# A change to a kernel

A Trainium2 kernel in raw Bass. Each change is traced through the code before it is run; then its result is given, and at the end why.

## The inputs

From the reference program:

~~~python
D_MODEL = 1024
BATCH = 1
SEQ = 256
DEPTH = 2
GRID_W = 64
CTX_LEN = 256
N_MIXERS = 3
D_FF = 2816
N_MOD = 9
EPS = 1e-6
SSD_D_INNER = 2 * D_MODEL
SSD_HEAD_DIM = 64
SSD_N_HEADS = SSD_D_INNER // SSD_HEAD_DIM
SSD_N_GROUPS = 4
SSD_D_STATE = 128
SSD_CONV_W = 5
SSD_CHUNK = 128
SSD_GN = SSD_N_GROUPS * SSD_D_STATE
SSD_CONV_DIM = SSD_D_INNER + 2 * SSD_GN
SSD_IN_DIM = SSD_D_INNER + SSD_CONV_DIM + 2 * SSD_N_HEADS
POOL_WINDOWS = (2, 4, 8, 16)
POOL_GROUPS = 4
POOL_GROUP_DIM = D_MODEL // POOL_GROUPS
HY_ORDER = 2
HY_SHORT_W = 3
HY_EMB_DIM = 33
HY_BANDS = (HY_EMB_DIM - 1) // 2
HY_FILTER_HIDDEN = 64
HY_MAX_DECAY = math.log(1e-2) / 0.3
HY_MIN_DECAY = math.log(1e-2) / 1.5
D_MIX = D_MODEL
HEAD_DIM = 64
N_Q_HEADS = 8
N_KV_HEADS = 2
GQA_GROUP = N_Q_HEADS // N_KV_HEADS
D_ATTN = N_Q_HEADS * HEAD_DIM
D_KV = N_KV_HEADS * HEAD_DIM
WINDOW = 128
ATT_BLOCK = 128
N_BUCKETS = 32
MAX_DISTANCE = 128
D_CONV = D_MIX // 4
CONV_WIDTH = 3
D_SGU = D_MIX // 4
SGU_GROUPS = 4
def setup_inputs(seed=0):
    out = dict(first_inputs(seed))
    for name, value in second_inputs(seed + 1).items():
        if name != "x":
            out[name + "_2"] = value
    return out
def setup_inputs(seed=0):
    import zlib
    import numpy as np
    out = dict(_drawn_inputs(seed))
    spreads = {}
    factors = {'ctx': 3.204,
     'ssd_conv_b': 5.695,
     'ssd_d': 4.73,
     'ssd_norm_g': 3.448,
     'pool_b': 6.861,
     'norm1_g_2': 5.423,
     'norm2_g_2': 8.0,
     'q_norm_g_2': 8.0,
     'k_norm_g_2': 8.0,
     'attn_sink_2': 7.869,
     'sgu_b_2': 8.0,
     'out_norm_g_2': 6.158}
    for name, (base, spread) in spreads.items():
        noise = np.random.default_rng([zlib.crc32(name.encode()), seed]).standard_normal(out[name].shape)
        drawn = base * np.exp(spread * noise) if base else spread * noise
        out[name] = __import__('jax').numpy.asarray(drawn.astype(out[name].dtype))
    for name, factor in factors.items():
        out[name] = (out[name] * factor).astype(out[name].dtype)
    return out
~~~

## The kernel

This version passes the check below. Parts that the changes do not touch are left out, as marked.

~~~python
from contextlib import ExitStack
import concourse.bass as bass
from concourse import mybir
F32 = mybir.dt.float32
F32R = mybir.dt.float32r
U32 = mybir.dt.uint32
ACT = mybir.ActivationFunctionType
ALU = mybir.AluOpType
AX_X = mybir.AxisListType.X
P = 128
D = 1024
KB = D // P
T = 256
TT = T // P
# ... lines 15 to 22 left out
D_INNER = H * HD
XB = D_INNER // P
CONV_W = 5
Q = 128
NCH = T // Q
HEADS, DH, KV = 8, 64, 2
BUCKETS, MAX_DIST, WINDOW = 32, 128, 128
# ... lines 30 to 36 stand in the diff
BASE, _n = {}, 0
for _name, _count in STAGES:
    BASE[_name] = _n
    _n += _count
def consumed(stage, i):
    return BASE[stage] + i + 1
ADA = [("ada_w", 0, 3, 6, 0, 2), ("ada_w", 1, 0, 6, 0, 0), ("ada_w", 1, 6, 3, 0, 0), ("w_ada2", 0, 0, 6, 2, 0), ("w_ada2", 1, 0, 6, 2, 0)]
# ... lines 44 to 52 left out
for _name, _count in [("c", 8), ("c_ctx", 8), ("c2", 8), ("ada_b0", 72), ("ada_b1", 72), ("norm_g", 48),
                      ("conv_w", 120), ("conv_b", 24), ("ssd_ng", 16), ("ssd_d", 16), ("dt_bias", 1), ("a_log", 1),
                      ("pool_b", 8), ("pool_scale", 8), ("final_g", 8), ("ada_b2_0", 48), ("ada_b2_1", 48),
                      ("n1g", 16), ("n2g", 16), ("qg", 2), ("kg", 2), ("conv_w2", 12), ("out_g", 16)]:
    COLS[_name] = (_at, _count)
    _at += _count
# ... lines 59 to 64 stand in the diff
        starts = {}
        def sb(name, shape, dt=F32):
            starts[name] = -(-nc.sbuf_base // 32) * 32
            return ctx.enter_context(nc.sbuf_tensor(name, shape, dt))
        def sem(name):
            return ctx.enter_context(nc.semaphore(name))
# ... lines 71 to 78 left out
        ident = sb("ident", [P, P])
# ... lines 80 to 95 left out
        thr = sb("thr", [P, 2, TOPK])
# ... lines 97 to 106 left out
        psum = ctx.enter_context(nc.psum_tensor("psum", [P, 8, 512], F32))
        def at(off, *dims):
            n = 1
            for d in dims:
                n *= d
            assert off + n <= AREA, (off, dims)
            v = arena[:, off:off + n]
            if len(dims) == 1:
                return v
            names = "abcde"[:len(dims)]
            return v.rearrange(f"p ({' '.join(names)}) -> p {' '.join(names)}",
                               **{k: d for k, d in zip(names, dims)})
# ... lines 119 to 122 left out
        aring = at(2048, ADA_RING, 2, D)
        asum = at(14336, 8, D)
        asum2 = at(22528, 3, D)
        arow = at(14336, 3, D)[0:2]
# ... lines 127 to 160 left out
        AO = 3072
        proj = at(AO, 16, T)
        merged = at(AO + 4096, 8, T)
        kd = at(AO + 6144, KV, T)
        rs5 = at(AO + 6656, 5, T)
        vtok = at(AO + 7936, TT, P)
        prob = at(AO + 8192, HEADS, T)
        probT = at(AO + 10240, HEADS, 2, P)
        small = at(AO + 12288, 8, HEADS)
        zpad = at(AO + 12352, 2, T + 2)
        cacc = at(AO + 12868, 2, T)
        vc = at(AO + 13380, 2, T)
        vrs = at(AO + 13892, 2, T)
        vntok = at(AO + 14404, TT, T)
# ... lines 175 to 188 stand in the diff
        topv = at(PO, 16, TOPK)
        topf = at(PO + 256, 16, TOPK)
        dtop = at(PO + 512, 16, TOPK)
        bestv = at(PO + 768, PH, TOPK)
        posf = at(PO + 896, PICKS)
        isum = at(PO + 1024, PICKS)
        jrem = at(PO + 1152, PICKS)
        e1 = at(PO + 1280, PICKS)
        e2 = at(PO + 1408, PICKS)
# ... lines 198 to 205 stand in the diff
        posi = sb("posi", [P, PICKS], U32)
        eidx = sb("eidx", [P, TT, PICKS], U32)
        ge = sq[:, :, :].rearrange("p a b -> p (a b)")
        tmp = hT[:, :, :].rearrange("p a b -> p (a b)")
        cols_in = sem("cols_in")
        x_in = sem("x_in")
# ... lines 212 to 317 left out
        h2t_done = sem("h2t_done")
        h2t_ready = sem("h2t_ready")
        keys_in = sem("keys_in")
        keys_done = sem("keys_done")
        score_ready = sem("score_ready")
        gsub_ready = sem("gsub_ready")
# ... lines 324 to 333 stand in the diff
        def modcol(m, i):
            return m[:, 8 * i:8 * i + 8]
        NORMS = [
            (xT, col("norm_g", 0, 8), modcol(mod0, 0), modcol(mod0, 1), (x_in, 16), 1),
            (hT, col("norm_g", 0, 8), modcol(mod0c, 0), modcol(mod0c, 1), (h_in_sem, 16), 1),
            (hT, col("norm_g", 8, 8), modcol(mod0c, 3), modcol(mod0c, 4), (h_ready, 1), 3),
# ... lines 340 to 358 left out
        def bank(b, off=0, n=512):
            return psum[:, b, off:off + n]
# ... lines 361 to 373 left out
        def _(sp):
# ... lines 375 to 388 left out
            def load_ffn(n, l, f):
                gate_w, up_w, down_w = (rows_of(A[k][l, f]) for k in ("ffn_w_gate", "ffn_w_up", "ffn_w_down"))
# ... lines 391 to 394 left out
                load(down_w[:, 0:2, :], 2, D)
                load(gate_w[:, :, 512:768], KB, 256)
                load(up_w[:, :, 512:768], KB, 256)
                load(down_w[:, 2:4, :], 2, D)
                name, layer, group, count, _, _ = ADA[n]
                ada = rows_of(A[name][layer])
# ... lines 401 to 405 left out
                first = loaded[0]
                with sp.Fori(0, (FFN_ITERS - 3) // 2, 1) as it:
                    for j in range(6):
                        slot = (first + j) % RING
                        sp.wait_ge(weights_consumed, it * 6 + (first + j - RING + 1))
                        if j % 3 < 2:
                            src = (gate_w, up_w)[j % 3][:, :, bass.ds(it * 512 + 256 * (3 + j // 3), 256)]
                            dst = wring[:, slot, :].rearrange("p (a b) -> p a b", a=KB)
                        else:
                            src = down_w[:, bass.ds(it * 4 + 2 * (2 + j // 3), 2), :]
                            dst = wring[:, slot, :].rearrange("p (a b) -> p a b", a=2)
                        sp.dma_start(dst, src).then_inc(weights_in[slot], 16)
                        for a in {0: (0,), 1: (1,), 2: (2,), 5: (3, 4, 5)}.get(j, ()):
                            if a >= count:
                                continue
# ... lines 421 to 425 left out
                            sp.dma_start(aring[:, a % ADA_RING], ada[:, bass.ds(it * 2, 2), (group + a) * D:(group + a + 1) * D]) \
                                .then_inc(ada_in[a], 16)
                loaded[0] += 6 * ((FFN_ITERS - 3) // 2)
                load(down_w[:, 2 * FFN_ITERS - 2:2 * FFN_ITERS, :], 2, D)
            sp.dma_start(cols[:], A["cols"]).then_inc(cols_in, 16)
            for group in range(3):
                for i in range(4):
                    load(rows_of(A["ada_w"][0])[:, 2 * i:2 * i + 2, group * D:(group + 1) * D], 2, D)
            load_ffn(0, 0, 0)
            load_ffn(1, 0, 0)
            w_ssd = rows_of(A["ssd_w_in"])
# ... lines 437 to 442 left out
            load_columns(A["ssd_w_out"], 8, 128)
            load_ffn(2, 0, 1)
            load_ffn(3, 1, 0)
            load(A["pool_w"].rearrange("g (k p) n -> p (g k) n", p=P), 8, 256)
            load_ffn(4, 1, 1)
            for l in range(2):
                for i in W_IN_ORDER:
                    load(rows_of(A["w_in2"][l])[:, :, 256 * i:256 * i + 256], KB, 256)
                load_columns(A["w_out2"][l], 4)
                if l == 0:
                    sp.wait_ge(mods_ready, 7)
                else:
                    sp.wait_ge(ytok_ready, 2)
                sp.dma_start(keys, A[f"keys{l}"]).then_inc(keys_in, 16)
                load_columns(A["peer_wq"][l], 8)
            sp.wait_ge(x_ready, stop or 11)
            sp.dma_start(A["out"], xT[:]).then_inc(out_stored, 16)
            sp.wait_ge(out_stored, 16)
        @block.tensor
        def _(pe):
# ... lines 463 to 468 left out
            def mm(out, lhsT, rhs, start, stop, shared=False):
                return nc.tensor.matmul(out, lhsT, rhs, start=start, stop=stop, skip_group_check=shared)
# ... lines 471 to 500 left out
            def ffn(n):
# ... lines 502 to 509 left out
                def half(t, out, it=0):
# ... lines 511 to 517 left out
                def down(t, s, first, last, it=0):
# ... lines 519 to 694 left out
            for g in range(4):
                for b in range(2):
                    for k in range(2):
                        ins = mm(bank(g, b * T, T), w[:, g, k, b * P:(b + 1) * P], pooled[:, 2 * g + k, :], k == 0, k == 1)
# ... lines 699 to 703 left out
            for l in range(2):
                norm_sums(9 + 2 * l)
                if l == 0:
                    pe.wait_ge(boh_in, 16)
                    pe.wait_ge(relx_in, 16)
                    mm(psum[0:HEADS, 6, 0:BSTEP], relx[0:BUCKETS + 1, :], boh[0:BUCKETS + 1, :], True, True) \
# ... lines 710 to 720 left out
                for b in range(5):
                    ins = mm(bank(4 + b // 2, (b % 2) * T, T), bones[:], sq[:, b, :], True, True)
# ... lines 723 to 725 left out
                for b in range(2):
                    ins = mm(bank(7, b * T, T), bones[:], proj[:, 14 + b, :], True, True)
                ins.then_inc(vsum_done, 1)
                pe.wait_ge(qkstd_ready, l + 1)
                for t in range(TT):
# ... lines 731 to 734 left out
                for b in range(2):
                    ins = mm(bank(4, b * T, T), bones[:], vsq[:, b, :], True, True)
# ... lines 737 to 739 left out
                for t in range(TT):
# ... lines 741 to 748 left out
                for t in range(TT):
                    for g in range(4):
                        out = psum[64 * (g % 2):64 * (g % 2) + 64, 6, t * T + (g // 2) * P:t * T + (g // 2 + 1) * P]
                        mm(out, vntok[:, t, g * DH:(g + 1) * DH], sgw[:, l, g, :], True, False)
                        ins = mm(out, ones[0:1, 0:DH], rowp[0:1, l, g, :], False, True)
# ... lines 754 to 758 left out
                for n in range(TT):
# ... lines 760 to 763 left out
                    for h in range(HEADS):
                        out = bank(place(h) // 2, (place(h) % 2) * T + lo, T - lo)
                        part = slice(64 * (h % 2), 64 * (h % 2) + 64)
                        mm(out, flip[:], bias_t[:, h, lo:T], True, False)
                        ins = mm(out, proj[part, h // 2, n * P:(n + 1) * P],
# ... lines 769 to 780 left out
                    for h in range(HEADS):
                        out = psum[64 * (h % 2):64 * (h % 2) + 64, 4, (h // 2) * P:(h // 2 + 1) * P]
                        for s in range(lo // P, 2):
                            ins = mm(out, vtok[:, n - 1 + s, (h // 4) * DH:(h // 4 + 1) * DH], probT[:, place(h), s, :],
# ... lines 785 to 788 left out
                for k in range(8):
                    g = 0 if k < 4 else 1 + (k - 4) // 2
                    ins = mm(bank(5 + g // 2, (g % 2) * T, T), ones[:], sq[:, k, :], k in (0, 4, 6), k in (3, 5, 7))
# ... lines 792 to 797 left out
                for t in range(TT):
# ... lines 799 to 801 left out
                def key_products(m):
# ... lines 803 to 806 left out
                    for a in range(4 * m, 4 * m + 4):
                        ins = mm(bank(4 + m, (a % 4) * P, P), qT[:, a, 0:P], keys[:, a, :], True, True)
                    ins.then_inc(keys_done, 1)
                for i in range(8):
                    project("wq", i, 8, wq_evicted, 8 * l, u, KB, 256)
                    if i in (2, 4, 6):
                        key_products((i - 2) // 2)
                key_products(3)
                for a in range(16):
                    ins = mm(bank(a // 4, (a % 4) * P, P), qT[:, a, P:T], keys[:, a, :], True, True)
# ... lines 817 to 822 stand in the diff
                    ins.then_inc(yt_done, 1)
        @block.scalar
        def _(act):
            def f(out, in_, fn, **kw):
                return nc.scalar.activation(out, in_, fn, **kw)
            act.dma_start(xT[:], A["xT"]).then_inc(x_in, 16)
            act.dma_start(hT[:], A["hT"]).then_inc(h_in_sem, 16)
            act.dma_start(rowp[:], A["sgu_b"]).then_inc(rows_in, 16)
            act.dma_start(sink[:], A["sink"].unsqueeze(0).to_broadcast([P, 2, HEADS])).then_inc(rows_in, 16)
# ... lines 832 to 835 left out
            f(exp_a[:], cols[0:64, COLS["a_log"][0]:COLS["a_log"][0] + 1], ACT.Exp).then_inc(act_step, 1)
            def norm(n):
# ... lines 838 to 844 left out
                f(std[:], bank(7, 0, T), ACT.Sqrt, scale=1.0 / D, bias=eps[:, 0:1]).then_inc(std_ready, 1)
                if n == FINAL:
                    return
                for k in range(KB):
                    act.wait_ge(un_ready, u_done(n) + k + 1)
                    f(u[:, k, :], u[:, k, :], ACT.Identity, bias=shift[:, k:k + 1]).then_inc(u_ready, 1)
                if n in FFN_NORM:
                    for k in range(0, KB, 2):
                        act.wait_ge(u_ready, u_done(n) + k + 2)
                        f(u_hi[:, k:k + 2, :], u[:, k:k + 2, :], ACT.Identity).then_inc(u_high, 1)
            def high(n, t, it=0):
# ... lines 856 to 861 left out
                f(whigh[:, t % HIGH_RING, :], wring[:, i % RING, :], ACT.Identity).then_inc(w_high, 1)
            def norm_ffn(m, n):
# ... lines 864 to 875 left out
                def high_hidden(i, it=0):
                    act.wait_ge(hid_full, it * 2 + (base + i + 1))
                    f(hid_hi[:, i % 2, :], hid[:, i % 2, :], ACT.Identity).then_inc(hid_high, 1)
# ... lines 879 to 890 left out
                with act.Fori(0, (FFN_ITERS - 3) // 2, 1) as it:
# ... lines 892 to 900 left out
            def decays(lat):
                act.wait_ge(diff_ready, lat + 1)
                f(diff[:], diff[:], ACT.Exp).then_inc(decay_ready, 1)
                f(eal[:], bank(6, 384, 128).rearrange("p (a b) -> p a b", a=NCH), ACT.Exp).then_inc(decay_ready, 1)
            def ssd_project(lat):
# ... lines 906 to 911 left out
                f(dt64[:, 0, :], psum[0:64, banks[0], 0:T], ACT.Identity, bias=cols[0:64, COLS["dt_bias"][0]:COLS["dt_bias"][0] + 1]) \
# ... lines 913 to 917 left out
                for i in range(nconv):
# ... lines 919 to 922 left out
                    f(raw[:, t % 3, :, 2:2 + T], bank(banks[(1 + i) % len(banks)]).rearrange("p (a b) -> p a b", a=2), ACT.Identity) \
                        .then_inc(proj_evicted, 1)
                    if i == 0:
                        act.wait_ge(negabs_ready, lat + 1)
                        f(dtw[:, 0, :], dtw[:, 0, :], ACT.Exp).then_inc(expabs_ready, 1)
# ... lines 928 to 941 left out
            for b in range(NCH * (H // 4) * 2):
# ... lines 943 to 946 left out
                f(eoff[:, b % 3, :], bank(BC_BANK[b % 3]), ACT.Exp).then_inc(expbc_ready, 1)
                f(decay[:, b % 3, :], decay[:, b % 3, :], ACT.Exp).then_inc(expseg_ready, 1)
# ... lines 949 to 951 left out
            f(grstd, psum[:, 0:2, :].rearrange("p a (b c) -> p (a b) c", b=2), ACT.Sqrt, scale=1.0 / 512, bias=eps[:, 0:1]) \
# ... lines 953 to 958 left out
            for l in range(2):
# ... lines 960 to 962 left out
                for p, i in enumerate(W_IN_ORDER):
                    act.wait_ge(weights_consumed, consumed(f"w_in{l}", p))
                    f(proj[:, 2 * i:2 * i + 2, :], bank(p % 4).rearrange("p (a b) -> p a b", a=2), ACT.Identity) \
# ... lines 966 to 969 left out
                    if p == 3:
                        act.wait_ge(qkms_ready, l + 1)
                        f(rs5.rearrange("p a b -> p (a b)"), psum[:, 4:7, :].rearrange("p a b -> p (a b)")[:, 0:5 * T], ACT.Sqrt,
                          scale=1.0 / DH, bias=eps[:, 0:1]).then_inc(qkstd_ready, 1)
# ... lines 974 to 976 left out
                    if p == 5:
                        act.wait_ge(vvar_done, l + 1)
                        f(vrs, bank(4).rearrange("p (a b) -> p a b", a=2), ACT.Sqrt, scale=1.0 / DH, bias=eps[:, 0:1]) \
                            .then_inc(vstd_ready, 1)
                for n in range(TT):
# ... lines 982 to 986 left out
                    for h in range(HEADS):
                        f(prob[:, h, lo:T], bank(h // 2, (h % 2) * T + lo, T - lo), ACT.Exp,
                          bias=small[:, 1, h:h + 1], accum_out=small[:, 2, h:h + 1])
                    f(small[:, 3, :], small[:, 3, :], ACT.Exp).then_inc(pexp_ready, 1)
# ... lines 991 to 994 left out
                f(ors[:, 0, :], bank(5, 0, T), ACT.Sqrt, scale=1.0 / 512, bias=eps[:, 0:1])
                f(ors[:, 1, :], bank(5, T, T), ACT.Sqrt, scale=1.0 / 256, bias=eps[:, 0:1])
                f(ors[:, 2, :], bank(6, 0, T), ACT.Sqrt, scale=1.0 / 256, bias=eps[:, 0:1]).then_inc(ostd_ready, 1)
                norm(10 + 2 * l)
                def scores(m):
                    act.wait_ge(keys_done, 5 * l + m + 1)
                    f(score[0][:, 4 * m:4 * m + 4, :], bank(4 + m).rearrange("p (a b) -> p a b", a=4), ACT.Identity).then_inc(score_ready, 1)
                for i in range(8):
                    act.wait_ge(weights_consumed, consumed(f"wq{l}", i))
                    f(qT[:, 2 * i:2 * i + 2, :], bank(i % 4).rearrange("p (a b) -> p a b", a=2), ACT.Identity) \
                        .then_inc(wq_evicted, 1)
                    if i in (2, 4, 6):
                        scores((i - 2) // 2)
# ... lines 1008 to 1019 stand in the diff
            v = nc.vector
            def tick(ins):
                ins.then_inc(dve_step, 1)
                steps[0] += 1
                return ins
            def settle():
                dve.wait_ge(dve_step, steps[0])
            def tt(out, a, b, op):
                return v.tensor_tensor(out, a, b, op)
            def stt(out, a, s, b, op0, op1):
                return v.scalar_tensor_tensor(out=out, in0=a, scalar=s, in1=b, op0=op0, op1=op1)
            def ts(out, a, s1, s2=None, op0=ALU.mult, op1=None):
                return v.tensor_scalar(out, a, s1, s2, op0, op1) if op1 is not None else v.tensor_scalar(out, a, s1, None, op0)
# ... lines 1033 to 1037 left out
            v.memset(gsum[0:1, 0, 1:2], 0.0).then_inc(ada_step, ADA_FREE)
            def mods_first(groups, n):
                for g in groups:
                    dve.wait_ge(weights_consumed, consumed("ada0", 4 * g + 3))
                    v.tensor_copy(arow[:, g, :], psum[0:2, 2 * g:2 * g + 2, :].rearrange("p a b -> p (a b)")).then_inc(arow_ready, 1)
# ... lines 1043 to 1045 left out
                tick(tt(mod0[:, lo:hi], ps[:, lo:hi, 0], col("ada_b0", lo, hi - lo), ALU.add))
                tt(mod0c[:, lo:hi], ps[:, lo:hi, 1], col("ada_b0", lo, hi - lo), ALU.add).then_inc(mods_ready, 1)
            def mods(n):
# ... lines 1049 to 1051 left out
                if also:
                    tick(tt(mod0c[:, KB * group:KB * (group + also)], bank(ADA_BANK[n], KB * count, KB * also), col(b, KB * group, KB * also), ALU.add))
                tt(out[:, KB * group:KB * (group + count)], bank(ADA_BANK[n], 0, KB * count), col(b, KB * group, KB * count), ALU.add) \
                    .then_inc(mods_ready, 1)
            def norm(n):
                src, g, _, scale, (ready, value), mods_count = NORMS[n]
                dve.wait_ge(ready, value)
                if n == FINAL:
# ... lines 1060 to 1063 left out
                    for k in range(KB):
                        ins = stt(xT[:, k, :], xT[:, k, :], col("final_g", k), rstd[:], ALU.mult, ALU.mult)
# ... lines 1066 to 1068 left out
                tick(stt(gscale[:, n, :], scale, 1.0, g, ALU.add, ALU.mult))
# ... lines 1070 to 1074 left out
                for k in range(KB):
                    stt(u[:, k, :], src[:, k, :], gscale[:, n, k:k + 1], rstd[:], ALU.mult, ALU.mult).then_inc(un_ready, 1)
# ... lines 1077 to 1087 left out
            def ffn(n):
# ... lines 1089 to 1099 left out
                tick(ts(hgate[:, n, :], FFN_GATE[n], 0.5))
# ... lines 1101 to 1119 left out
                def condition(t, it):
                    dve.wait_ge(ada_in[t], it * 16 + 16 * (slot_uses[t] + 1))
                    for k in range(2):
                        for which in range(1 + (t < also)):
# ... lines 1124 to 1126 left out
                            stt(dst, aring[:, t % ADA_RING, k, :], cpair[:, k, (1 if which else vec):(1 if which else vec) + 1], dst,
                                ALU.mult, ALU.add).then_inc(ada_step, 1)
                with dve.Fori(0, ADA_TURNS, 1) as it:
                    dve.wait_ge(ada_step, it * ADA_STEPS[n] + ADA_BASE[n])
                    v.tensor_copy(cpair[:], silu_c[:, bass.ds(it * 2, 2), :]).then_inc(cpair_set, 1)
# ... lines 1132 to 1143 left out
                for d in range(KB):
                    ins = stt(dst[:, d, :], bank(d // 2, (d % 2) * T, T), hgate[:, n, d:d + 1], dst[:, d, :], ALU.mult, ALU.add)
# ... lines 1146 to 1161 left out
            def softplus(lat):
# ... lines 1163 to 1167 left out
                stt(e, val, -1.0, val, ALU.mult, ALU.min).then_inc(negabs_ready, 1)
# ... lines 1169 to 1189 left out
                ts(a, dt, exp_a[:, 0:1], -1.0, ALU.mult, ALU.mult).then_inc(dt_ready, 1)
# ... lines 1191 to 1246 left out
            def states(k, d, c, dst, src, first):
# ... lines 1248 to 1258 left out
                else:
                    tt(dst, dst, psum_state, ALU.add).then_inc(state_added, 1)
# ... lines 1261 to 1399 left out
            def tables():
                dve.wait_ge(brow_done, 1)
                v.tensor_copy(brow[0:HEADS, :], psum[0:HEADS, 6, 0:BSTEP]).then_inc(brow_ready, 1)
# ... lines 1403 to 1424 left out
            def attend(l):
                def short_conv():
# ... lines 1427 to 1430 left out
                    for k in range(3):
                        for b in range(2):
# ... lines 1433 to 1435 left out
                            else:
                                ins = stt(cacc[:, b, :], zpad[:, b, k:k + T], w, cacc[:, b, :], ALU.mult, ALU.add)
# ... lines 1438 to 1441 left out
                tick(ts(gq8, col("qg", l), DH ** -0.5))
# ... lines 1443 to 1446 left out
                for b in range(5):
                    ins = stt(proj[:, b, :], proj[:, b, :], gq8 if b < 4 else col("kg", l), rs5[:, b, :], ALU.mult, ALU.mult)
                tick(ins)
                settle()
                for kv in range(KV):
                    for half in range(2):
                        ins = v.tensor_copy(kd[64 * half:64 * half + 64, kv, :], proj[64 * kv:64 * kv + 64, 4, :])
# ... lines 1454 to 1457 left out
                stt(vc, bank(7).rearrange("p (a b) -> p a b", a=2), -1.0 / DH, proj[:, 14:16, :], ALU.mult, ALU.add) \
# ... lines 1459 to 1466 left out
                for t in range(TT):
# ... lines 1468 to 1472 left out
                for n in range(TT):
# ... lines 1474 to 1476 left out
                    logits = psum[:, 0:4, :].rearrange("p a (b s) -> p (a b) s", b=2)[:, :, lo:T]
# ... lines 1478 to 1481 left out
                    tick(ts(nm, mx, -1.0))
                    settle()
                    tt(es, sink[:, l, :], nm, ALU.add).then_inc(nmax_ready, 1)
# ... lines 1485 to 1487 left out
                    tick(tt(den, rsum, es, ALU.add))
# ... lines 1489 to 1495 left out
                    v.tensor_copy(probT[:, :, s0:2, :].rearrange("p h s q -> p h (s q)"),
                                  psum[:, 4:8, :].rearrange("p a (b s) -> p (a b) s", b=2)[:, :, lo:T]).then_inc(probT_ready, 1)
                    dve.wait_ge(pv_done, r + 1)
                    v.tensor_copy(merged[:, 0:4, n * P:(n + 1) * P], bank(4).rearrange("p (a b) -> p a b", a=4)).then_inc(pv_evicted, 1)
                v.memset(gsum[:, 0, :], 0.0).then_inc(heads_ready, 1)
# ... lines 1501 to 1504 left out
                for k in range(8):
                    g = 0 if k < 4 else 1 + (k - 4) // 2
                    ins = stt(merged[:, k, :], merged[:, k, :], col("out_g", 8 * l + k), ors[:, g, :], ALU.mult, ALU.mult)
                ins.then_inc(merged_ready, 1)
                for i in range(4):
                    dve.wait_ge(weights_consumed, consumed(f"w_out{l}", i))
                    for b in range(2):
                        k = 2 * i + b
                        ins = stt(xT[:, k, :], bank(i, b * T, T), mod2[:, l, 16 + k:17 + k], xT[:, k, :], ALU.mult, ALU.add)
                ins.then_inc(x_ready, 1)
            def candidates(t, lo, hi):
                top16(topv, topi, score[t], rep, lo, hi)
                tick(v.tensor_copy(topf[:, lo:hi, :], topi[:, lo:hi, :]))
                heads = slice(lo // 2, hi // 2)
                tv = topv.rearrange("p (h two) k -> p h two k", two=2)[:, heads]
                shape = [P, (hi - lo) // 2, TOPK, TOPK]
                tick(tt(cand[:, heads], tv[:, :, 0, :].unsqueeze(3).to_broadcast(shape),
                        tv[:, :, 1, :].unsqueeze(2).to_broadcast(shape), ALU.add))
                settle()
                tick(v.tensor_copy(dtop[:, lo:hi, 0:1], topf[:, lo:hi, 0:1]))
                tick(tt(dtop[:, lo:hi, 1:], topf[:, lo:hi, 1:], topf[:, lo:hi, 0:TOPK - 1], ALU.subtract))
                settle()
            def best_pairs(lo, hi):
                top16(bestv, posi[:].rearrange("p (h k) -> p h k", h=PH), cand.rearrange("p h a b -> p h (a b)"), rep2, lo, hi)
            def experts(t, lo, hi):
                n = hi - lo
                picks = slice(lo * TOPK, hi * TOPK)
                tick(v.tensor_copy(posf[:, picks], posi[:, picks]))
                settle()
                geb = ge.rearrange("p (a m) -> p a m", m=TOPK)[:, picks]
                ge4 = ge.rearrange("p (h k m) -> p h k m", h=PH, k=TOPK)[:, lo:hi]
                tmpb = tmp.rearrange("p (a m) -> p a m", m=TOPK)[:, picks]
                tmp4 = tmp.rearrange("p (h k m) -> p h k m", h=PH, k=TOPK)[:, lo:hi]
                dt4 = dtop.rearrange("p (h two) m -> p h two m", two=2)[:, lo:hi]
                for half, (where, found) in enumerate(((posf, e1), (jrem, e2))):
                    tick(tt(geb, where[:, picks].unsqueeze(2).to_broadcast([P, n * TOPK, TOPK]),
                            thr[:, half:half + 1, :].to_broadcast([P, n * TOPK, TOPK]), ALU.is_ge))
                    settle()
                    if half == 0:
                        tick(v.tensor_reduce(isum[:, picks], geb, AX_X, ALU.add))
                    tick(tt(tmp4, ge4, dt4[:, :, half, :].unsqueeze(2).to_broadcast([P, n, TOPK, TOPK]), ALU.mult))
                    settle()
                    tick(v.tensor_reduce(found[:, picks], tmpb, AX_X, ALU.add))
                    if half == 0:
                        tick(stt(jrem[:, picks], isum[:, picks], -float(TOPK), posf[:, picks], ALU.mult, ALU.add))
                    settle()
                tick(stt(e1[:, picks], e1[:, picks], float(KEYS), e2[:, picks], ALU.mult, ALU.add))
                settle()
                ins = v.tensor_copy(eidx[:, t, picks], e1[:, picks])
                if hi == PH:
                    ins.then_inc(eidx_ready, 1)
                else:
                    tick(ins)
                    settle()
            def gate_exponents():
                tt(gsub, bestv, bestv[:, :, 0:1].to_broadcast([P, PH, TOPK]), ALU.subtract).then_inc(gsub_ready, 1)
            def gates(l, t):
                dve.wait_ge(gexp_ready, 2 * l + t + 1)
                tick(v.tensor_reduce(gsum[:, 0, :], gsub, AX_X, ALU.add))
                settle()
                tick(v.reciprocal(gsum[:, 1, :], gsum[:, 0, :]))
                settle()
# ... lines 1567 to 1601 stand in the diff
                    tables()
                attend(l)
                norm(10 + 2 * l)
                dve.wait_ge(h2t_done, l + 1)
                v.tensor_copy(h2tok.rearrange("p a b -> p (a b)"), psum[:, 4:8, :].rearrange("p a b -> p (a b)")).then_inc(h2t_ready, 1)
                for m in range(4):
                    dve.wait_ge(score_ready, 5 * l + m + 1)
                    candidates(0, 4 * m, 4 * m + 4)
                    best_pairs(2 * m, 2 * m + 2)
                    if m % 2:
# ... lines 1612 to 1628 stand in the diff
                        ins = stt(xT[:, k, t * P:(t + 1) * P], bank(2 * t + k // 4, (k % 4) * P, P), mod2[:, l, 40 + k:41 + k],
                                  xT[:, k, t * P:(t + 1) * P], ALU.mult, ALU.add)
                ins.then_inc(x_ready, 1)
        @block.gpsimd
        def _(pool):
            g = nc.gpsimd
# ... lines 1635 to 1640 left out
            for m, start, op, base, step, mult in ((ident, 0.0, ALU.not_equal, 0, -1, 1), (flip, 0.0, ALU.not_equal, 1 - P, 1, 1),
# ... lines 1642 to 1645 left out
            for i, (step, base) in enumerate(((TOPK, 0), (1, -TOPK))):
                each(g.iota(thr[:, i, :], pattern=[[step, TOPK]], base=base, channel_multiplier=0,
# ... lines 1648 to 1665 left out
            pool.dma_start(rcnt, A["rcnt"].unsqueeze(0).to_broadcast([P, 4, T])).then_inc(rcnt_in, 16)
            pool.wait_ge(mods_ready, 6)
            clear_sums(4)
            pool.wait_ge(x_ready, 7)
            pool.dma_start(sgw, A["sgu_w"]).then_inc(sgw_in, 16)
            pool.dma_start(boh[0:BUCKETS + 1, :], A["bias_onehot"]).then_inc(boh_in, 16)
            pool.dma_start(relx[0:BUCKETS + 1, :], A["rel_bias"]).then_inc(relx_in, 16)
            pool.wait_ge(brow_ready, 1)
# ... lines 1674 to 1692 stand in the diff
    from concourse.bass_utils import run_bass_kernel_spmd as run
    I = {k: np.asarray(v) for k, v in inputs.items()}
    def column(a):
        return np.ascontiguousarray(a).reshape(-1, P).T
    def pad64(a):
        return np.concatenate([a.reshape(64, 1), np.zeros((64, 1), np.float32)])
    parts = {
        "c": column(I["c"]), "c_ctx": column(I["c_ctx"]), "c2": column(I["c_2"]),
        "ada_b0": column(I["ada_b"][0]), "ada_b1": column(I["ada_b"][1]), "norm_g": column(I["norm_g"]),
        "conv_w": column(I["ssd_conv_w"][0]), "conv_b": column(I["ssd_conv_b"][0]), "ssd_ng": column(I["ssd_norm_g"][0]),
        "ssd_d": column(np.repeat(I["ssd_d"][0], HD)), "dt_bias": pad64(I["ssd_dt_bias"][0]), "a_log": pad64(I["ssd_a_log"][0]),
        "pool_b": column(I["pool_b"][0]), "pool_scale": column(I["pool_scale"][0]), "final_g": column(I["final_g"]),
        "ada_b2_0": column(I["b_ada_2"][0]), "ada_b2_1": column(I["b_ada_2"][1]),
        "n1g": column(I["norm1_g_2"]), "n2g": column(I["norm2_g_2"]),
        "qg": np.tile(I["q_norm_g_2"], (1, 2)).T, "kg": np.tile(I["k_norm_g_2"], (1, 2)).T,
        "conv_w2": column(I["conv_w_2"]), "out_g": column(I["out_norm_g_2"]),
    }
    cols = np.concatenate([parts[k] for k in COLS], axis=1)
    assert cols.shape == (P, N_COLS)
    def counts(n, w):
        pos = np.arange(n)
        return np.minimum(pos + (w - w // 2), n) - np.maximum(pos - w // 2, 0)
    rcnt = np.stack([1.0 / np.outer(counts(4, w), counts(64, w)).reshape(-1) for w in (2, 4, 8, 16)]).astype(np.float32)
    dist = 255 - np.arange(BSTEP)
    half = BUCKETS // 2
    dd = np.maximum(dist, 0)
    ratio = np.log(np.maximum(dd, 1).astype(np.float32) / np.float32(half)) / np.float32(np.log(MAX_DIST / half))
    large = np.minimum(half + (ratio * np.float32(BUCKETS - half)).astype(np.int32), BUCKETS - 1)
    bucket = np.where(dd < half, dd, large)
    ok = (dist >= 0) & (dist < WINDOW)
    onehot = np.zeros((BUCKETS + 1, BSTEP), np.float32)
    onehot[bucket[ok], np.arange(BSTEP)[ok]] = 1.0
    onehot[BUCKETS, ~ok] = NEG
    rel = np.concatenate([I["rel_bias_2"], np.ones((1, HEADS), np.float32)])
    def blocks(a):
        return np.ascontiguousarray(a[0].T.reshape(KB, P, T).transpose(1, 0, 2))
    arrays = {
        "xT": blocks(I["x"]), "hT": blocks(I["ctx"]), "cols": np.ascontiguousarray(cols),
        "ada_w": I["ada_w"], "ffn_w_gate": I["ffn_w_gate"], "ffn_w_up": I["ffn_w_up"], "ffn_w_down": I["ffn_w_down"],
        "ssd_w_in": I["ssd_w_in"][0], "ssd_w_out": I["ssd_w_out"][0], "pool_w": I["pool_w"][0],
        "w_ada2": I["w_ada_2"], "w_in2": I["w_in_2"], "w_out2": I["w_out_2"], "peer_wq": I["peer_wq_2"],
        "rcnt": rcnt, "bias_onehot": onehot, "rel_bias": rel, "sink": np.ascontiguousarray(I["attn_sink_2"].reshape(2, HEADS // 2, 2).transpose(0, 2, 1).reshape(2, HEADS)),
        "sgu_b": I["sgu_b_2"][None], "sgu_w": np.ascontiguousarray(I["sgu_w_2"].transpose(3, 0, 1, 2)),
# ... lines 1736 to 1743 stand in the diff
    A["bias_scratch"] = nc.dram_tensor("bias_scratch", (HEADS, BSTEP), F32, kind="Internal").ap()
    A["out"] = nc.dram_tensor("out", (P, KB, T), F32, kind="ExternalOutput").ap()
    program(nc, A)
    r = run(nc, [{f"in_{k}": a for k, a in arrays.items()}], core_ids=[0])
    out = np.asarray(r.results[0]["out"])
    return np.ascontiguousarray(out.transpose(1, 0, 2).reshape(D, T).T)[None]
~~~

## The check

Each version is built for the chip and then run in the instruction-level simulator with its race detector on. The run must end, and the outputs must be finite and agree with the reference within bounds. A version can fail by a data race, a semaphore race, a deadlock, NaN or inf, wrong values, a read of memory that it has not written, or a refusal by the build. The simulator fills memory that was never written with NaN and refuses most reads of bytes that still belong to an earlier tile.

## Change 1, to the kernel above

~~~diff
--- before.py
+++ after.py
@@ -30,7 +30,14 @@
 NEG = -1e30
 PH, TOPK, KEYS = 8, 16, 128
 PICKS = PH * TOPK
-SLOTS = 16
+SLOTS = 8
+DIAGS = 4
+def on_vector(k):
+    return k % 4 == 3
+def pe_picks(n):
+    return 3 * (n // 4) + min(n % 4, 3)
+def dve_picks(n):
+    return n // 4
 STAGES = [("ada0", 12), ("ffn0", 33), ("ffn1", 33), ("proj_ctx", 11), ("proj_lat", 21), ("ssd_out", 8), ("ffn2", 33), ("ffn3", 33), ("pool", 1), ("ffn4", 33)]
 for _l in range(2):
     STAGES += [(f"w_in{_l}", 8), (f"w_out{_l}", 4), (f"wq{_l}", 8)]
@@ -59,6 +66,7 @@
 N_COLS = _at
 W_IN_ORDER = (0, 1, 2, 7, 6, 3, 4, 5)
 BSTEP = 384
+GATE_AT = 48
 def program(nc, A, stop=None):
     ctx = ExitStack()
     with ctx:
@@ -175,14 +183,15 @@
         ors = at(AO + 14916, 3, T)
         gq8 = at(AO + 15684, 1)
         vsq = at(AO + 15700, 2, T)
-        rows = at(AO, SLOTS, D)
+        rows = at(AO, SLOTS, 2 * D)
         qT = at(AO, 16, T)
         score = [at(AO + 4096, 16, KEYS), u[:, :, :].rearrange("p a b -> p (a b)").rearrange("p (a b) -> p a b", a=16)]
         rep = sq[:, :, :].rearrange("p a b -> p (a b)").rearrange("p (a b) -> p a b", a=16)
         rep2 = sq[:, :, :]
         cand = hT[:, :, :].rearrange("p h (a b) -> p h a b", a=TOPK)
         h2tok = at(AO + 16384, TT, D)
-        yacc = at(AO + 18432, 2, D)
+        yacc = at(AO + 18432, D)
+        diag = at(AO + 19456, DIAGS, P)
         keys = at(AO + 18432, 16, KEYS)
         ytok = h2tok
         PO = AO + 20480
@@ -198,8 +207,6 @@
         gate = at(PO + 1536, TT, PICKS)
         dots = at(PO + 1792, TT, PICKS)
         wexp = at(PO + 2048, TT, PICKS)
-        dots16 = at(PO + 2304, TOPK)
-        w16 = at(PO + 2320, TOPK)
         gsum = at(PO + 2336, 2, PH)
         gsub = at(PO + 2352, PH, TOPK)
         topi = sb("topi", [P, 16, TOPK], U32)
@@ -324,10 +331,12 @@
         gexp_ready = sem("gexp_ready")
         eidx_ready = sem("eidx_ready")
         row_in = [sem(f"row_in{i}") for i in range(SLOTS)]
-        rows_free = sem("rows_free")
-        dots_saved = sem("dots_saved")
-        dots_ready = sem("dots_ready")
-        gelu_ready = sem("gelu_ready")
+        dot_done = sem("dot_done")
+        gelu_done = sem("gelu_done")
+        weight_done = sem("weight_done")
+        diag_ready = sem("diag_ready")
+        row_used_pe = sem("row_used_pe")
+        row_used_dve = sem("row_used_dve")
         ytok_ready = sem("ytok_ready")
         yt_done = sem("yt_done")
         out_stored = sem("out_stored")
@@ -817,6 +826,17 @@
                 ins.then_inc(keys_done, 1)
                 pe.wait_ge(score_ready, 5 * l + 5)
                 for t in range(TT):
+                    for k in range(PICKS):
+                        if on_vector(k):
+                            continue
+                        n = PICKS * (2 * l + t) + k
+                        i = pe_picks(n)
+                        pe.wait_ge(diag_ready, i + 1)
+                        for half in range(2):
+                            ins = mm(bank(4 + 2 * t + half), diag[:, i % DIAGS, :],
+                                     rows[:, n % SLOTS, D + 512 * half:D + 512 * half + 512], k == 0, k == PICKS - 2)
+                        ins.then_inc(row_used_pe, 1)
+                for t in range(TT):
                     pe.wait_ge(ytok_ready, 2 * l + t + 1)
                     for k in range(KB):
                         ins = transpose(bank(2 * t + k // 4, (k % 4) * P, P), ytok[:, t, k * P:(k + 1) * P])
@@ -1008,12 +1028,28 @@
                 scores(3)
                 act.wait_ge(keys_done, 5 * l + 5)
                 f(score[1].rearrange("p a b -> p (a b)"), psum[:, 0:4, :].rearrange("p a b -> p (a b)"), ACT.Identity).then_inc(score_ready, 1)
+                act.wait_ge(gsub_ready, 2 * l + 1)
+                f(gsub, gsub, ACT.Exp).then_inc(gexp_ready, 1)
                 for t in range(TT):
-                    act.wait_ge(gsub_ready, 2 * l + t + 1)
-                    f(gsub, gsub, ACT.Exp).then_inc(gexp_ready, 1)
-                for t in range(TT):
-                    act.wait_ge(dots_ready, 2 * l + t + 1)
-                    f(wexp[:, t, :], dots[:, t, :], ACT.Gelu).then_inc(gelu_ready, 1)
+                    for k in range(0, PICKS, 2):
+                        n = PICKS * (2 * l + t) + k
+                        act.wait_ge(dot_done, n + 2)
+                        f(wexp[:, t, k:k + 2], dots[:, t, k:k + 2], ACT.Gelu).then_inc(gelu_done, 1)
+                        act.wait_ge(gelu_done, n // 2 + 1)
+                        for j in range(2):
+                            f(wexp[:, t, k + j:k + j + 1], wexp[:, t, k + j:k + j + 1], ACT.Identity,
+                              scale=gate[:, t, k + j:k + j + 1]).then_inc(weight_done, 1)
+                        for j in range(2):
+                            if on_vector(k + j):
+                                continue
+                            i = pe_picks(n + j)
+                            act.wait_ge(weight_done, n + j + 1)
+                            if i >= DIAGS:
+                                act.wait_ge(row_used_pe, i - DIAGS + 1)
+                            f(diag[:, i % DIAGS, :], ident[:], ACT.Identity, scale=wexp[:, t, k + j:k + j + 1]).then_inc(diag_ready, 1)
+                        if t == 0 and k == GATE_AT:
+                            act.wait_ge(gsub_ready, 2 * l + 2)
+                            f(gsub, gsub, ACT.Exp).then_inc(gexp_ready, 1)
         @block.vector
         def _(dve):
             steps = [0]
@@ -1567,35 +1603,50 @@
                 tick(tt(gate[:, t, :].rearrange("p (h k) -> p h k", h=PH), gsub,
                         gsum[:, 1, :].unsqueeze(2).to_broadcast([P, PH, TOPK]), ALU.mult))
                 settle()
-            def expert_dots(l, t, first, last):
-                head0 = 32 * l + 8 * t + first
-                with dve.Fori(0, last - first, 1) as it:
-                    for j in range(TOPK):
-                        dve.wait_ge(row_in[j], it * 16 + 16 * (head0 + 1))
-                        v.scalar_tensor_tensor(out=rows[:, j, :], in0=rows[:, j, :], scalar=1.0, in1=h2tok[:, t, :],
-                                               op0=ALU.mult, op1=ALU.mult, accum_out=dots16[:, j:j + 1]).then_inc(rows_free, 1)
-                    dve.wait_ge(rows_free, it * TOPK + (TOPK * (head0 + 1)))
-                    v.tensor_copy(dots[:, t, bass.ds(it * TOPK + first * TOPK, TOPK)], dots16).then_inc(dots_saved, 1)
-                    dve.wait_ge(dots_saved, it + (head0 + 1))
-                if last == PH:
-                    v.memset(gsum[:, 0, :], 0.0).then_inc(dots_ready, 1)
-            def expert_sum(l, t):
-                head0 = 32 * l + 16 + 8 * t
-                dve.wait_ge(gelu_ready, 2 * l + t + 1)
-                tick(tt(wexp[:, t, :], wexp[:, t, :], gate[:, t, :], ALU.mult))
-                tick(v.memset(yacc, 0.0))
-                settle()
-                with dve.Fori(0, PH, 1) as it:
-                    v.tensor_copy(w16, wexp[:, t, bass.ds(it * TOPK, TOPK)]).then_inc(dots_saved, 1)
-                    dve.wait_ge(dots_saved, it + (32 * l + 16 + 8 * t + 1))
-                    for j in range(TOPK):
-                        dve.wait_ge(row_in[j], it * 16 + 16 * (head0 + 1))
-                        dve.wait_ge(rows_free, it * TOPK + (TOPK * head0 + j - 1))
-                        stt(yacc[:, j % 2, :], rows[:, j, :], w16[:, j:j + 1], yacc[:, j % 2, :], ALU.mult, ALU.add) \
-                            .then_inc(rows_free, 1)
-                    dve.wait_ge(rows_free, it * TOPK + (TOPK * (head0 + 1)))
-                tt(ytok[:, t, :], yacc[:, 0, :], yacc[:, 1, :], ALU.add).then_inc(ytok_ready, 1)
+            def expert_picks(l, t, first, last, beside=()):
+                beside = iter(beside)
+                for k in range(first, last):
+                    n = PICKS * (2 * l + t) + k
+                    dve.wait_ge(row_in[n % SLOTS], 16 * (n // SLOTS + 1))
+                    v.tensor_tensor_reduce(out=rows[:, n % SLOTS, 0:D], in0=rows[:, n % SLOTS, 0:D], in1=h2tok[:, t, :], scale=1.0, scalar=0.0,
+                                           op0=ALU.mult, op1=ALU.add, accum_out=dots[:, t, k:k + 1]).then_inc(dot_done, 1)
+                    if k % 2 == 0:
+                        continue
+                    if k >= 3 and on_vector(k - 2):
+                        expert_sum(l, t, k - 2)
+                    next(beside, None)
+                if last == PICKS:
+                    expert_sum(l, t, PICKS - 1)
+            def expert_sum(l, t, k):
+                n = PICKS * (2 * l + t) + k
+                dve.wait_ge(weight_done, n + 1)
+                up = rows[:, n % SLOTS, D:2 * D]
+                w = wexp[:, t, k:k + 1]
+                if k == 3:
+                    ins = ts(yacc, up, w)
+                else:
+                    dve.wait_ge(row_used_dve, dve_picks(n))
+                    ins = stt(yacc, up, w, yacc, ALU.mult, ALU.add)
+                ins.then_inc(row_used_dve, 1)
+            def expert_total(l, t):
+                n = PICKS * (2 * l + t + 1)
+                dve.wait_ge(row_used_dve, dve_picks(n))
+                dve.wait_ge(row_used_pe, pe_picks(n))
+                tt(ytok[:, t, :], yacc, psum[:, 4 + 2 * t:6 + 2 * t, :].rearrange("p a b -> p (a b)"), ALU.add).then_inc(ytok_ready, 1)
                 dve.wait_ge(ytok_ready, 2 * l + t + 1)
+            def second_picks(l):
+                dve.wait_ge(score_ready, 5 * l + 5)
+                for m in range(4):
+                    candidates(1, 4 * m, 4 * m + 4)
+                    yield
+                    best_pairs(2 * m, 2 * m + 2)
+                    yield
+                    if m % 2:
+                        experts(1, 2 * m - 2, 2 * m + 2)
+                        yield
+                gate_exponents()
+                yield
+                gates(l, 1)
             for l in range(2):
                 norm(9 + 2 * l)
                 if l == 0:
@@ -1612,17 +1663,9 @@
                         experts(0, 2 * m - 2, 2 * m + 2)
                 gate_exponents()
                 gates(l, 0)
-                dve.wait_ge(score_ready, 5 * l + 5)
-                candidates(1, 0, 16)
-                expert_dots(l, 0, 0, PH // 2)
-                best_pairs(0, PH)
-                experts(1, 0, PH)
-                gate_exponents()
-                gates(l, 1)
-                expert_dots(l, 0, PH // 2, PH)
-                expert_dots(l, 1, 0, PH)
                 for t in range(TT):
-                    expert_sum(l, t)
+                    expert_picks(l, t, 0, PICKS, second_picks(l) if t == 0 else ())
+                    expert_total(l, t)
                 for t in range(TT):
                     dve.wait_ge(yt_done, 2 * l + t + 1)
                     for k in range(KB):
@@ -1674,19 +1717,22 @@
             pool.dma_start(A["bias_scratch"], brow[0:HEADS, :]).then_inc(brow_out, 16)
             pool.wait_ge(brow_out, 16)
             pool.dma_start(bias_t, bass.AP(A["bias_scratch"].tensor, 0, [[1, P], [BSTEP, HEADS], [1, T]])).then_inc(bias_in, 16)
-            def gather(l, table, t, phase):
+            def gather(l, t):
                 pool.wait_ge(eidx_ready, 2 * l + t + 1)
                 pool.wait_ge(keys_done, 5 * l + 5)
                 for k in range(PICKS):
-                    n = PICKS * (4 * l + phase) + k
+                    n = PICKS * (2 * l + t) + k
                     if n >= SLOTS:
-                        pool.wait_ge(rows_free, n - SLOTS + 1)
-                    pool.indirect_dma_start(out=rows[:, n % SLOTS, :], out_offset=None, in_=A[table],
+                        if on_vector(k):
+                            pool.wait_ge(row_used_dve, dve_picks(n - SLOTS + 1))
+                        else:
+                            pool.wait_ge(row_used_pe, pe_picks(n - SLOTS + 1))
+                    pool.indirect_dma_start(out=rows[:, n % SLOTS, :], out_offset=None, in_=A[f"peer{l}"],
                                             in_offset=bass.IndirectOffsetOnAxis(ap=eidx[:, t, k:k + 1], axis=0)) \
                         .then_inc(row_in[n % SLOTS], 16)
             for l in range(2):
-                for phase in range(4):
-                    gather(l, f"peer_{'down' if phase < 2 else 'up'}{l}", phase % 2, phase)
+                for t in range(TT):
+                    gather(l, t)
 def kernel(**inputs):
     import numpy as np
     import concourse.bacc as bacc
@@ -1736,8 +1782,7 @@
     }
     for l in range(2):
         arrays[f"keys{l}"] = np.ascontiguousarray(I["peer_sub_keys_2"][l].reshape(16, KEYS, P).transpose(2, 0, 1))
-        arrays[f"peer_down{l}"] = I["peer_down_2"][l]
-        arrays[f"peer_up{l}"] = I["peer_up_2"][l]
+        arrays[f"peer{l}"] = np.concatenate([I["peer_down_2"][l], I["peer_up_2"][l]], axis=1)
     arrays = {k: np.ascontiguousarray(a) for k, a in arrays.items()}
     nc = bacc.Bacc("TRN2", target_bir_lowering=False, num_devices=1)
     A = {k: nc.dram_tensor(f"in_{k}", a.shape, F32, kind="ExternalInput").ap() for k, a in arrays.items()}
~~~

### Trace

1. The hunks, in order.
 - Constants: `SLOTS` 16→8, `DIAGS = 4`, `on_vector`, `pe_picks`, `dve_picks`, `GATE_AT = 48`.
 - Arena: `rows` becomes [8, 2D], `yacc` is one D row, `diag` is new, `dots16` and `w16` go.
 - Semaphores: `rows_free`, `dots_saved`, `dots_ready`, `gelu_ready` go; `dot_done`, `gelu_done`, `weight_done`, `diag_ready`, `row_used_pe`, `row_used_dve` come.
 - PE: diag matmuls into banks 4 to 7 before the transposes.
 - ACT: first `gexp_ready` before the loop, then Gelu, weights and diags per pair, with the second gate Exp at `GATE_AT`.
 - DVE: `expert_picks`, `expert_sum`, `expert_total`, and the generator `second_picks`.
 - Pool and host: one gather per pick from the concatenated `peer{l}` table.

2. Arena. `rows` is 8·2048 = 16384 floats, AO to AO+16384, the same extent as 16·1024. `h2tok` ends at AO+18432, `yacc` at AO+19456, `diag` at AO+19968, below `PO` = AO+20480. Do `yacc` and `diag` damage `keys` (AO+18432 to AO+20480)? ACT waits `act.wait_ge(keys_done, 5 * l + 5)` before any diag, and DVE reaches `yacc` only behind `row_in`, whose gather waits `keys_done` at 5l+5. For l=1 the key load waits `sp.wait_ge(ytok_ready, 2)`, and each total first waits for all PE and DVE picks. That closes the reuse.

3. `rows` also covers `qT` and `score[0]`. Slot 2 (AO+4096 to AO+6144) is exactly `score[0]`. The gather waits `eidx_ready` 2l+1, which follows the last `experts(0, ...)` and therefore all first-half candidates. `qT` reads are covered by `keys_done`. Closed.

4. Slot counting. Picks 0, 1, 2 are PE's and 3 is DVE's; n and n−8 share a class. Gather 8 waits `row_used_pe` ≥ `pe_picks(1)` = 1. Gather 11 waits `row_used_dve` ≥ `dve_picks(4)` = 1, which is pick 3. Gather 23 waits `dve_picks(16)` = 4, which is pick 15. Could a PE-consumed slot be refilled while its dot still reads the lower half? The matmul waits `diag_ready`, the diag waits `weight_done`, the weight follows `gelu_done`, and Gelu waits `dot_done`. The chain covers the dot.

5. Matmul groups. For each t, start is k=0 and stop is `PICKS - 2` = 126; 126 % 4 = 2, so it is a PE pick. Banks 4,5 serve t=0 and 6,7 serve t=1, one group to a bank, so one first matmul does not clear another group's bits (the Trainium skill's PSUM page: the clear covers a whole bank across the written quadrants). Earlier contents were key products, evicted by ACT; PE waits `score_ready` 5l+5. The transposes use banks 0 to 3. `expert_total` has one PSUM input and one SBUF input, which is legal for VectorE.

6. ACT and DVE pair loop, first trips with l=0, t=0. DVE does dots 0 and 1, so `dot_done` = 2; ACT passes `n + 2` = 2 and applies Gelu. `gelu_done` reaches 1, then the two weights give `weight_done` = 2. Diag 0 waits 1, diag 1 waits 2. At k=5 DVE runs `expert_sum` for pick 3, waiting `weight_done` ≥ 4, which ACT supplies after `dot_done` ≥ 4. Pick 7's sum waits `row_used_dve` ≥ `dve_picks(7)` = 1. Diag 4 waits `row_used_pe` ≥ 1. Nothing in these first trips is circular.

7. The generator. How many resumptions does `second_picks` need? `next(beside, None)` runs once at each odd k.
 - m=0: candidates at k=1, best_pairs at k=3.
 - m=1: k=5, k=7, and experts at k=9.
 - m=2: k=11, k=13.
 - m=3: k=15, k=17, and experts at k=19.
 - `gate_exponents()` at k=21, raising `gsub_ready` to 2.
 - `gates(l, 1)` at k=23.

8. What does `gates(0, 1)` need? Its first line is `dve.wait_ge(gexp_ready, 2 * l + t + 1)`, so 2. ACT increments `gexp_ready` once before the loop, for t=0. The second increment stands under `if t == 0 and k == GATE_AT:`, with `GATE_AT = 48`, at the end of that iteration. To get there ACT must pass `act.wait_ge(dot_done, n + 2)` for every even k up to 48, ending at 50.

9. Could DVE have produced 50 dots by then? At k=23 it has issued dots 0 to 23, so `dot_done` is at most 24. ACT finishes k=22 (needs 24) and stops at k=24, needing 26. DVE's next dot, 24, follows the `gates` wait in its own instruction stream. The architecture page of the Trainium skill gives each engine its own stream and program counter, so the wait in front of dot 24 holds it back.

10. Is there another supplier? `gexp_ready` is raised only by the two ACT lines in the rewritten block. `dot_done` is raised only in `expert_picks`. Step 4's gather of picks 24 onward cannot help, because a filled row does not increment `dot_done`. Does the even-k `continue` delay the generator? Step 7 already counts only odd k; reaching k=49 would need 25 resumptions, and the generator has 12. So DVE waits for `gexp_ready` = 2 and ACT waits for `dot_done` = 26.

11. Remaining places. `gate[:, 0]` is settled by `gates(l, 0)` before the first dot. `gsub` for t=1 is written after `gates(l, 0)` has read it and settled. `yacc` is first written by the k=3 multiply, so no memset is missing. `peer{l}` rows are 2D wide, matching a `rows` slot. `tensor_tensor_reduce` writes in place over its first input with `accum_out`, all in SBUF; the Trainium skill does not say how the builder treats that call, and the printed operands show no conflict.

12. Weighing. The cycle of steps 8 to 10 is fixed by counts and occurs on every schedule, in layer 0 at pick 23, before any final output. No race found on the way precedes it. A refusal of the new vector instruction is a small residual possibility. The forecast is a deadlock between VectorE and ScalarE.

Verdict before the run: it deadlocks (chance of passing: 3 in 100).

### Result

The version deadlocked.

~~~text
DeadlockException: Deadlock detected!
simulate(): machine quiescent with 46 timeline(s) still parked — deadlock:
  core 0 I-10281: parked on SemWait { wait: SyncWait { sync_type: semaphore, id: 234, ant_name: Some("dot_done"), wait_mode: sem_ge_imm, wait_value: Some(26), wait_reg: None }, receive_overhead_ns: 8 }
  core 0 I-15272: parked on SemWait { wait: SyncWait { sync_type: semaphore, id: 224, ant_name: Some("gexp_ready"), wait_mode: sem_ge_imm, wait_value: Some(2), wait_reg: None }, receive_overhead_ns: 7 }
  core 0 I-17489: parked on SemWait { wait: SyncWait { sync_type: semaphore, id: 239, ant_name: Some("row_used_dve"), wait_mode: sem_ge_imm, wait_value: Some(6), wait_reg: None }, receive_overhead_ns: 8 }
  core 0 I-7266: parked on SemWait { wait: SyncWait { sync_type: semaphore, id: 237, ant_name: Some("diag_ready"), wait_mode: sem_ge_imm, wait_value: Some(19), wait_reg: None }, receive_overhead_ns: 29 }
[cut]
~~~

## Trying a fix

Steps 7 to 10 found this. The message's `dot_done` 26 is ScalarE at k=24, `gexp_ready` 2 is VectorE in `gates(0, 1)` at k=23. `row_used_dve` 6 is the gather of pick 31 and `diag_ready` 19 is TensorE at pick 24, both downstream. `GATE_AT = 48` set it off.

~~~diff
--- before.py
+++ after.py
@@ -67,5 +67,5 @@
 W_IN_ORDER = (0, 1, 2, 7, 6, 3, 4, 5)
 BSTEP = 384
-GATE_AT = 48
+GATE_AT = 22
 def program(nc, A, stop=None):
     ctx = ExitStack()
~~~

The trip at k=22 needs `dot_done` 24, which VectorE issues before `gates`, and `gsub_ready` 2 comes at k=21. The sum of pick 19 at k=21 needs `weight_done` 20, supplied by the trip at k=18, so values 18 to 22 all avoid a cycle. Layer 1 shifts every count equally. What remains is a fault the early stop hid, in slot reuse at later picks, in the totals or in accuracy; the recount finds none. Chance of passing: 88 in 100.

The patched version passed the check.

The run confirms the count: with `GATE_AT = 22` both layers finish and agree with the reference; the patched version was not run on a chip. This cures the cycle and adds no wait, giving up only the late place of the second gate Exp. Thirteen more `yield`s before `gates(l, 1)` would also serve by the counts (not run).

"values 18 to 22 all avoid a cycle" is false: the loop is `range(0, PICKS, 2)`, so 19 and 21 never match `k` and the second Exp would never be issued. Only 18, 20 and 22 serve.

## Why change 1 failed

A wait is satisfiable only if the engine that supplies it can get there without work that the waiting engine has yet to issue. This follows from in-order streams and the semaphore counts. Before the change ScalarE issued both gate Exps ahead of its first `dots_ready` wait. The second did follow the 64 dots of `expert_dots(l, 0, 0, PH // 2)` through `gsub_ready`, but VectorE issued those before `gates(l, 1)`, so it needed no dot that VectorE had yet to issue. A chip would hang too (not run): the Trainium skill's page on debugging hangs lists unsatisfiable semaphore waits as a cause.

The trace in hindsight. The forecast was right. Steps 7 to 10 decided it, and they hold: the turn at which `gates` is called, the dots issued by then, and the lack of another supplier.

The results settle one open doubt. Step 11 left the builder's treatment of `tensor_tensor_reduce` unsettled; the failing version built and ran until the deadlock, and the patched version keeps that call and passes. The slot arithmetic of step 4 agrees with the parked gather, since `dve_picks(24)` is 6. The trace named no second fault, and the passing run shows none. Step 10's claim that nothing else raises `gexp_ready` also covers left-out lines; the parked wait for 2 bears it out.

To carry over. When work is interleaved by a generator resumed once per loop turn, count the turn at which its blocking wait is issued, and check that the other engine's release needs no more producer steps than have been issued by that turn.
